# A change to a kernel

A Trainium2 kernel in raw Bass. Each change is traced through the code before it is run; then its result is given, and at the end why.

## The inputs

From the reference program:

~~~python
D_MODEL = 2048
BATCH = 1
SEQ = 512
DEPTH = 1
DEC_BATCH = 8
DEC_SEQ = 8
PAST_LEN = 4096
PAGE_SIZE = 128
HEAD_DIM = 128
N_Q_HEADS = 8
N_KV_HEADS = 2
ATTN_W = N_Q_HEADS * HEAD_DIM
KV_W = N_KV_HEADS * HEAD_DIM
LRU_W = D_MODEL // 2
N_LRU_BLOCKS = 8
LRU_BLOCK = LRU_W // N_LRU_BLOCKS
CONV_W = 4
LRU_C = 8.0
MIX_W = ATTN_W + LRU_W
IN_W = ATTN_W + 2 * KV_W + 2 * LRU_W
D_FF = 4 * D_MODEL
WINDOW = 128
ATTN_BLOCK = WINDOW
N_BUCKETS = 32
MAX_DISTANCE = 128
N_META = 16
EPS = 1e-6
kernel_name = "hymba_griffin_swa_sink_hybrid_step"
_drawn_inputs = setup_inputs
def setup_inputs(seed: int = 0) -> dict:
    key = jax.random.key(seed)
    ks = jax.random.split(key, 32)
    f32 = jnp.float32
    def nrm(k, shape, scale):
        return jax.random.normal(k, shape, f32) * scale
    kv_buf = min(WINDOW, PAST_LEN)
    u = jax.random.uniform(ks[15], (DEPTH, LRU_W), f32, 0.9, 0.999)
    a0 = u ** (1.0 / LRU_C)
    lru_lambda = jnp.log(a0) - jnp.log1p(-a0)
    return {
        "x_prompt": nrm(ks[0], (BATCH, SEQ, D_MODEL), 1.0),
        "x_sample": nrm(ks[1], (DEC_BATCH, DEC_SEQ, D_MODEL), 1.0),
        "cache_k_win": nrm(ks[2], (DEPTH, DEC_BATCH, kv_buf, N_KV_HEADS, HEAD_DIM), 1.0),
        "cache_v_win": nrm(ks[3], (DEPTH, DEC_BATCH, kv_buf, N_KV_HEADS, HEAD_DIM), 1.0),
        "state_conv": nrm(ks[4], (DEPTH, DEC_BATCH, CONV_W - 1, LRU_W), 1.0),
        "state_lru": nrm(ks[5], (DEPTH, DEC_BATCH, LRU_W), 0.5),
        "meta_tokens": nrm(ks[6], (N_META, D_MODEL), 1.0),
        "norm_mix_g": 1.0 + nrm(ks[7], (DEPTH, D_MODEL), 0.02),
        "w_in": nrm(ks[8], (DEPTH, D_MODEL, IN_W), D_MODEL ** -0.5),
        "conv_w": nrm(ks[9], (DEPTH, CONV_W, LRU_W), CONV_W ** -0.5),
        "conv_b": nrm(ks[10], (DEPTH, LRU_W), 0.01),
        "w_gate_a": nrm(ks[11], (DEPTH, N_LRU_BLOCKS, LRU_BLOCK, LRU_BLOCK), LRU_BLOCK ** -0.5),
        "b_gate_a": nrm(ks[12], (DEPTH, LRU_W), 0.01),
        "w_gate_x": nrm(ks[13], (DEPTH, N_LRU_BLOCKS, LRU_BLOCK, LRU_BLOCK), LRU_BLOCK ** -0.5),
        "b_gate_x": nrm(ks[14], (DEPTH, LRU_W), 0.01),
        "lru_lambda": lru_lambda,
        "attn_sinks": nrm(ks[16], (DEPTH, N_Q_HEADS), 1.0),
        "rel_bias": nrm(ks[17], (N_BUCKETS, N_Q_HEADS), 0.5),
        "attn_out_g": 1.0 + nrm(ks[18], (DEPTH, ATTN_W), 0.02),
        "rec_out_g": 1.0 + nrm(ks[19], (DEPTH, LRU_W), 0.02),
        "w_out": nrm(ks[20], (DEPTH, MIX_W, D_MODEL), MIX_W ** -0.5),
        "norm_mlp_g": 1.0 + nrm(ks[21], (DEPTH, D_MODEL), 0.02),
        "w_up": nrm(ks[22], (DEPTH, D_MODEL, D_FF), D_MODEL ** -0.5),
        "w_down": nrm(ks[23], (DEPTH, D_FF, D_MODEL), D_FF ** -0.5),
        "final_norm_g": 1.0 + nrm(ks[24], (D_MODEL,), 0.02),
    }
def setup_inputs(seed=0):
    import zlib
    import numpy as np
    out = dict(_drawn_inputs(seed))
    spreads = {}
    factors = {'b_gate_a': 24.069,
     'b_gate_x': 8.0,
     'attn_sinks': 8.0,
     'attn_out_g': 72.186,
     'rec_out_g': 68.452,
     'norm_mlp_g': 13.315,
     'final_norm_g': 22.616}
    for name, (base, spread) in spreads.items():
        noise = np.random.default_rng([zlib.crc32(name.encode()), seed]).standard_normal(out[name].shape)
        drawn = base * np.exp(spread * noise) if base else spread * noise
        out[name] = __import__('jax').numpy.asarray(drawn.astype(out[name].dtype))
    for name, factor in factors.items():
        out[name] = (out[name] * factor).astype(out[name].dtype)
    return out
~~~

## The kernel

This version passes the check below. Parts that the changes do not touch are left out, as marked.

~~~python
from contextlib import ExitStack
import numpy as np
import concourse.bass as bass
from concourse import mybir
F32 = mybir.dt.float32
F32R = mybir.dt.float32r
ALU = mybir.AluOpType
ACT = mybir.ActivationFunctionType
AX = mybir.AxisListType
P = 128
D_MODEL = 2048
SEQ = 512
META = 16
DEC_B = 8
DEC_T = 8
HEADS = 8
KV = 2
GQ = HEADS // KV
WINDOW = 128
LRU_W = 1024
NB = LRU_W // P
# ... lines 22 to 24 left out
BUCKETS = 32
# ... lines 26 to 28 left out
T = TP + TS
HALF = T // 2
TA = T - META
HA = TA // 2
KT = D_MODEL // P
# ... lines 34 to 41 left out
RING = 4
RAW = 2
SLABS_REC = 2 * NB * 2
SLABS_QKV = (HEADS + 2 * KV) * 2
SLABS_IN = SLABS_REC + SLABS_QKV
SLABS_OUT = KT * 2
FC = 8
CHUNKS = D_FF // P // FC
SLABS_CHUNK = FC * 2 + KT
S_OUT = SLABS_IN
# ... lines 52 to 58 stand in the diff
SCALE = 128 ** -0.5
MASKED = -1e30
GY = 384
GELU_C = float(np.sqrt(2.0 / np.pi))
GELU_K = 0.044715 ** 0.5
_COLS = [("g_mix", KT), ("conv_w", CONV_W * NB), ("conv_b", NB), ("b_a", NB), ("b_x", NB), ("lam", NB),
         ("g_att", HEADS), ("g_rec", NB), ("g_mlp", KT), ("g_fin", KT), ("sink_p", HEADS), ("sink_s", KV),
# ... lines 66 to 72 left out
UNITS = [("prompt", i, g) for g in range(KV) for i in range(SEQ // P)] + [("sample", i, g) for g in range(KV) for i in range(2)]
NU = len(UNITS)
# ... lines 75 to 81 left out
        self.eng, self.sem, self.base, self.k = eng, sem, 0, 0
# ... lines 83 to 90 left out
def hymba_layer(nc, weights, x_t, params, consts, rel_bias, onehot, gy_mask, w_gates, cache_kt, cache_v,
# ... lines 92 to 95 left out
    TILE = T * 4
# ... lines 97 to 101 left out
    def sb(name, shape, dt, offset):
        return nc.alloc_sbuf_tensor_at(name, [P] + shape, dt, offset=offset)
# ... lines 104 to 107 left out
    reg_h = region(KT * TILE)
    act_hi = sb("act_hi", [KT, T], F32R, reg_a)
    act_lo = sb("act_lo", [KT, T], F32R, reg_a + KT * TILE)
    w_raw = small("w_raw", [RAW, SLAB])
    w_hi = small("w_hi", [RING, SLAB_K, P], F32R)
    w_lo = small("w_lo", [RING, SLAB_K, P], F32R)
# ... lines 114 to 116 left out
    rb = small("rb", [T])
    acc = small("acc", [T])
    sq = small("sq", [2, T])
    conv_out = small("conv_out", [NB, 9, HIST])
    lru_out = small("lru_out", [NB, 1 + DEC_B])
    sp2 = small("sp2", [NB])
    spt = small("spt", [4, NB])
# ... lines 124 to 131 stand in the diff
    ident, ones = con[:, 0, :], con[:, 1, :]
    x_raw = sb("x_raw", [KT, T], F32, reg_x)
    h_res = sb("h_res", [KT, T], F32, reg_x)
    xp = sb("xp", [CONV_IN], F32, reg_x)
    LB = (CONV_IN * 4 + 31) // 32 * 32
    xc = sb("xc", [LT], F32, reg_x + LB)
    t_a = sb("t_a", [LT], F32, reg_x + 2 * LB)
    t_x = sb("t_x", [LT], F32, reg_x + 3 * LB)
    t_r = sb("t_r", [LT], F32, reg_x + 4 * LB)
    t_s = sb("t_s", [LT], F32, reg_x + 5 * LB)
    gel = sb("gel", [TA], F32, reg_x + 6 * LB)
# ... lines 143 to 146 left out
    v_tok = sb("v_tok", [6, KV, P], F32, at)
    bias_s = sb("bias_s", [2, KV, P + TS], F32, at + 6144)
    q_s = sb("q_s", [KV, 2 * P], F32, at + 6144 + 3072)
    bias_p = sb("bias_p", [HEADS, 2 * P], F32, at + 6144 + 3072 + 2048)
    assert 19456 + 8192 <= (KT - 2 * KV) * TILE and 9 * LB <= (KT - 2 * KV) * TILE
    rec = sb("rec", [NB, T], F32, reg_h)
    q = sb("q", [HEADS, T], F32, reg_h + NB * TILE)
    ck = sb("ck", [DEC_B, KV, P], F32, reg_a)
    cv = sb("cv", [DEC_B, KV, P], F32, reg_a + 8192)
    probs = [sb("probs0", [GQ, 2 * P], F32, at + 19456), sb("probs1", [GQ, 2 * P], F32, at + 19456 + 4096),
# ... lines 157 to 162 stand in the diff
    relb = sb("relb", [HEADS], F32, reg_h + NB * TILE + 4 * GY)
    gym = sb("gym", [GY], F32, reg_h + NB * TILE + 4 * GY + 32)
    gy = sb("gy", [GY], F32, reg_h + NB * TILE + 8 * GY + 32)
    ps = ctx.enter_context(nc.psum_tensor("ps", [P, 8, BANK], F32))
    def sem(name):
        return ctx.enter_context(nc.semaphore(name))
    raw_landed = [sem(f"raw_landed{i}") for i in range(RAW)]
    x_landed = [sem(f"x_landed{i}") for i in range(8)]
    h_landed = [sem(f"h_landed{i}") for i in range(4)]
    par_landed = sem("par_landed")
    con_landed = sem("con_landed")
    rel_landed = sem("rel_landed")
# ... lines 175 to 179 left out
    lo_ready = sem("lo_ready")
    slab_used = sem("slab_used")
    group_out = sem("group_out")
    xhi_ready = sem("xhi_ready")
    xlo_ready = sem("xlo_ready")
    x_squared = sem("x_squared")
    x_added = sem("x_added")
    sums_ready = sem("sums_ready")
    root_ready = sem("root_ready")
    var_ready = sem("var_ready")
    diag_ready = sem("diag_ready")
    spread_ready = sem("spread_ready")
    x_pool_summed = sem("x_pool_summed")
    sp_atanh = sem("sp_atanh")
    rb_ready = sem("rb_ready")
    gy_ps_ready = sem("gy_ps_ready")
    gy_ready = sem("gy_ready")
    sp_exp = sem("sp_exp")
    sp_ready = sem("sp_ready")
    hist_ready = sem("hist_ready")
# ... lines 200 to 212 left out
    rec_squared = sem("rec_squared")
    rec_added = sem("rec_added")
    rec_scaled = sem("rec_scaled")
# ... lines 216 to 221 left out
    probs_ready = sem("probs_ready")
    pt_ready = sem("pt_ready")
    pt_copied = sem("pt_copied")
# ... lines 225 to 231 stand in the diff
    hid_split = sem("hid_split")
    hid_ready = sem("hid_ready")
    y_ready = sem("y_ready")
    stored = sem("stored")
    dve_step = sem("dve_step")
    act_step = sem("act_step")
    pool_step = sem("pool_step")
    def col(name, i=0, n=1):
        a = COL[name][0]
        return par[:, a + i:a + i + n]
    def dcol(name, i):
        return par[:, bass.ds(i + COL[name][0], 1)]
    def acc_pair(b, width=HA):
        return ps[:, 2 * b:2 * b + 2, 0:width]
    def live(buf, k=None):
        return halves(buf[:, META:T] if k is None else buf[:, k, META:T])
    def live_at(flat, k):
        return flat[:, bass.ds(k * T + META, TA)]
# ... lines 250 to 254 left out
    h_f = h_res[:, :, :].rearrange("p k t -> p (k t)")
# ... lines 256 to 259 left out
    def halves(ap):
        return ap.rearrange("p (h n) -> p h n", h=2)
    block = ctx.enter_context(nc.Block())
    @block.sync
    def _(sp):
        def raw_load(i, slot, wait):
            if wait:
                sp.wait_ge(hi_ready, i * RAW + (slot - 1))
                sp.wait_ge(lo_ready, i * RAW + (slot - 1))
# ... lines 269 to 297 left out
    def _(pe):
        def products(slot, k, buf, hi, lo, kk, first, last, meta=False):
# ... lines 300 to 307 left out
        def slab(s, slot, buf, hi, lo, k0, first, last, ready=None, meta=False):
            pe.wait_ge(hi_ready, s + 1)
            pe.wait_ge(lo_ready, s + 1)
            for k in range(SLAB_K):
                if ready is not None:
                    ready(k)
                ins = products(slot, k, buf, hi, lo, k0 + k, first and k == 0, last and k == SLAB_K - 1, meta)
            ins.then_inc(slab_used, 1)
        def group(g, s, slot, buf, hi, lo, ready=None, wait=True, meta=False):
            if wait:
                pe.wait_ge(group_out, g - 1)
            slab(s, slot, buf, hi, lo, 0, True, False, ready, meta)
            slab(s + 1, slot + 1, buf, hi, lo, 8, False, True, None if ready is None else (lambda k: ready(8 + k)), meta)
        def token_sums(*parts, meta=False):
# ... lines 322 to 327 left out
            ins.then_inc(sums_ready, 1)
        def spread(n, meta=False):
            rest = T - (0 if meta else META) - BANK
            pe.wait_ge(diag_ready, n + 1)
            nc.tensor.matmul(ps[:, 5, :], ones, diag[:, 0:BANK], start=True, stop=True)
            nc.tensor.matmul(ps[:, 6, 0:rest], ones, diag[:, BANK:BANK + rest], start=True, stop=True)\
                .then_inc(spread_ready, 1)
        def xready(k):
            pe.wait_ge(xhi_ready, k + 1)
            pe.wait_ge(xlo_ready, k + 1)
        def gates(n):
# ... lines 339 to 341 left out
                for half in range(2):
                    ins = nc.tensor.matmul(ps[:, 4 + 2 * gi + half, 0:LH], gate_w[:, gi, :],
                                           xc[:, half * LH:(half + 1) * LH], start=True, stop=True)
# ... lines 345 to 355 stand in the diff
                    pe.wait_ge(hi_ready, s + 1)
                    pe.wait_ge(lo_ready, s + 1)
# ... lines 358 to 367 stand in the diff
        pe.wait_ge(gy_ready, 1)
        gates(0)
        slab(5, 1, 0, act_hi, act_lo, 8, False, True, meta=True)
        group(3, 6, 2, 1, act_hi, act_lo)
        gates(1)
        with pe.Fori(2, NB) as n:
            group(n * 2, n * 4, 0, 0, act_hi, act_lo, meta=True)
            group(n * 2 + 1, n * 4 + 2, 2, 1, act_hi, act_lo)
            gates(n)
# ... lines 377 to 382 stand in the diff
        pe.wait_ge(tanh_x, NB)
        for b in range(SEQ // P):
            for g in range(KV):
# ... lines 386 to 388 left out
        for g in range(KV):
            nc.tensor.transpose(ps[0:META, 6, g * P:(g + 1) * P], kv[:, KV + g, 0:META], ident)
        pe.wait_ge(var_ready, 2)
# ... lines 392 to 404 stand in the diff
        def scores(u):
            kind, i, g = UNITS[u]
            b0 = 4 + 2 * (u % 2)
# ... lines 408 to 437 left out
        def weighted(u):
# ... lines 439 to 441 left out
            if u >= 2:
                pe.wait_ge(o_copied, u - 1)
# ... lines 444 to 458 left out
        pe.wait_ge(group_out, G_OUT - 2)
# ... lines 460 to 463 left out
        pe.wait_ge(group_out, G_OUT - 1)
        for u in range(NU):
            turned(u)
            if u == 0:
                pe.wait_ge(group_out, G_OUT)
            if u + 3 == NU_PROMPT:
                pe.wait_ge(qs_ready, KV)
                pe.wait_ge(cache_landed, 32)
            if u + 3 < NU:
                scores(u + 3)
            weighted(u)
        def rec_ready_k(k):
            pe.wait_ge(xhi_ready, KT + k + 1)
            pe.wait_ge(xlo_ready, KT + k + 1)
        def att_ready_k(k):
# ... lines 479 to 496 stand in the diff
        def up_pair(g, s):
            group(g, s, 0, 0, act_hi, act_lo)
            group(g + 1, s + 2, 2, 1, act_hi, act_lo)
        def down_four(g, s, ready=None):
            for b in range(4):
                pe.wait_ge(group_out, g + b - 1)
                slab(s + b, b, b % 2, hid_hi, hid_lo, 0, True, True, ready if b == 0 else None)
        def chunk(c, first):
            if first:
                group(G_MLP, S_MLP, 0, 0, act_hi, act_lo, ready=hready)
                pe.wait_ge(h_added, KT)
                token_sums(acc)
                pe.wait_ge(group_out, G_MLP)
                slab(S_MLP + 2, 2, 1, act_hi, act_lo, 0, True, False)
# ... lines 511 to 521 left out
        pe.wait_ge(h_added, 2 * KT)
# ... lines 523 to 525 left out
    def _(act):
        step = Steps(act, act_step)
        def w_high(s, slot, free=True):
            act.wait_ge(raw_landed[slot % RAW], s * 8 + (16 - 8 * (slot % RAW)))
            if free:
                act.wait_ge(slab_used, s - (RING - 1))
            nc.scalar.activation(w_hi[:, slot, :, :], w_raw[:, slot % RAW, :].rearrange("p (k n) -> p k n", k=SLAB_K),
                                 ACT.Copy).then_inc(hi_ready, 1)
        def root(n):
            act.wait_ge(var_ready, n + 1)
            nc.scalar.activation(nrm[:, 0, :], nrm[:, 1, :], ACT.Sqrt).then_inc(root_ready, 1)
        act.wait_ge(sp_exp, 1)
        nc.scalar.activation(spt[:, 1, :], spt[:, 0, :], ACT.Exp).then_inc(sp_exp, 1)
        w_high(0, 0, False)
        for k in range(KT):
            if k % 2 == 0:
                act.wait_ge(x_landed[k // 2], 16)
            nc.scalar.activation(act_hi[:, k, :], x_raw[:, k, :], ACT.Copy, scale=col("g_mix", k))\
                .then_inc(xhi_ready, 1)
            if k in (0, 6, 9):
                w_high({0: 1, 6: 2, 9: 3}[k], {0: 1, 6: 2, 9: 3}[k], False)
            if k >= X_POOL:
                j = k - X_POOL
# ... lines 549 to 557 stand in the diff
            nc.scalar.activation(xc[:, :], xp[:, 0:LT], ACT.Identity, bias=dcol("conv_b", n),
                                 scale=dcol("conv_w", n)).then_inc(tap0_ready, 1)
        def square_rec(n):
            act.wait_ge(rec_ready, n + 1)
            act.wait_ge(rec_added, n)
            nc.scalar.activation(sq[:, 0, META:T], live_at(rec_f, n), ACT.Square).then_inc(rec_squared, 1)
        def gelu_and_gates(n):
            act.wait_ge(group_out, n * 2 + 2)
            nc.scalar.activation(gel_t[:, :], gel[:, :], ACT.Square, scale=GELU_K).then_inc(g_squared, 1)
            act.wait_ge(g_poly, n + 1)
            nc.scalar.activation(gel_t[:, :], gel_t[:, :], ACT.Tanh, scale=GELU_C).then_inc(g_tanh, 1)
        def gates(n):
            act.wait_ge(gates_ready, n + 1)
            nc.scalar.activation(t_a[:, :].rearrange("p (h n) -> p h n", h=2), ps[:, 4:6, 0:LH], ACT.Tanh,
                                 bias=half_b[:, 0, bass.ds(n, 1)], scale=0.5).then_inc(tanh_a, 1)
            nc.scalar.activation(t_x[:, :].rearrange("p (h n) -> p h n", h=2), ps[:, 6:8, 0:LH], ACT.Tanh,
                                 bias=half_b[:, 1, bass.ds(n, 1)], scale=0.5).then_inc(tanh_x, 1)
            act.wait_ge(tanh_a, n + 1)
            nc.scalar.activation(t_a[:, :], t_a[:, :], ACT.Tanh, bias=sp2[:, bass.ds(n, 1)],
# ... lines 577 to 589 stand in the diff
            high(7)
# ... lines 591 to 596 stand in the diff
        root(1)
        act.wait_ge(vt_ready, 1)
        nc.scalar.activation(v_tok[:, 1:5, :, :].rearrange("p b g d -> p (b g d)").rearrange("p (c n) -> p c n", c=2),
                             ps[:, 4:6, :], ACT.Copy).then_inc(v_copied, 1)
        nc.scalar.activation(v_tok[0:META, 0, :, :], ps[0:META, 6, 0:KV * P].rearrange("p (g d) -> p g d", g=KV),
                             ACT.Copy).then_inc(v_copied, 1)
        nc.scalar.activation(v_tok[0:TS, 5, :, :], ps[0:TS, 7, 0:KV * P].rearrange("p (g d) -> p g d", g=KV),
                             ACT.Copy).then_inc(v_copied, 1)
# ... lines 605 to 643 left out
        def pt_copy(u):
# ... lines 645 to 648 left out
            if kind == "prompt" and i > 0:
                nc.scalar.activation(probs_t[:, :, :, :], ps[:, 0:2, :].rearrange("p c (h n) -> p c h n", h=GQ),
                                     ACT.Copy).then_inc(pt_copied, 1)
            elif kind == "prompt":
                nc.scalar.activation(probs_t[0:META, 0, :, :], ps[0:META, 0, :].rearrange("p (h n) -> p h n", h=GQ),
                                     ACT.Copy).then_inc(act_step, 1)
                nc.scalar.activation(probs_t[:, 1, :, :], ps[:, 1, :].rearrange("p (h n) -> p h n", h=GQ),
                                     ACT.Copy).then_inc(pt_copied, 1)
            else:
                nc.scalar.activation(probs_t[:, 0, 0, :], ps[:, 0, 0:P], ACT.Copy).then_inc(act_step, 1)
                nc.scalar.activation(probs_t[0:TS, 1, 0, :], ps[0:TS, 1, 0:P], ACT.Copy).then_inc(pt_copied, 1)
# ... lines 660 to 667 left out
        act.wait_ge(rec_scaled, NB)
        for u in range(NU + 1):
            if 2 <= u < NU:
                exps(u)
            if u < NB:
                nc.scalar.activation(act_hi[:, 8 + u, META:T], rec[:, u, META:T], ACT.Copy).then_inc(xhi_ready, 1)
            if u >= 1:
                pt_copy(u - 1)
        act.wait_ge(s_ready, NU)
        act.wait_ge(o_ready, NU)
        act.wait_ge(negmax_ready, NU)
        act.wait_ge(stored, 16 * 5)
# ... lines 680 to 704 stand in the diff
            act.wait_ge(group_out, g + 1)
            nc.scalar.activation(mlp_b[:, META:T], mlp_a[:, META:T], ACT.Square).then_inc(square_ready, 1)
        def chunk(c, last):
            s = c * SLABS_CHUNK + S_MLP
            with act.Fori(0, FC // 2) as f:
                for b in range(2):
                    w_high(s + f * 4 + 4 + 2 * b, 2 * b)
                    w_high(s + f * 4 + 4 + 2 * b + 1, 2 * b + 1)
                    square_hid(c * G_CHUNK + f * 2 + (G_MLP + b))
# ... lines 714 to 717 left out
            else:
                for m in range(KT):
                    if m + 4 < KT:
                        w_high(SLABS - KT + m + 4, m % 4)
                    act.wait_ge(group_out, G_MLP + CHUNKS * G_CHUNK - KT + m + 1)
                    act.wait_ge(h_added, KT + m - 1)
                    nc.scalar.activation(sq[:, m % 2, META:T], h_res[:, m, META:T], ACT.Square).then_inc(h_squared, 1)
# ... lines 725 to 727 left out
        root(4)
    @block.gpsimd
    def _(pool):
        step = Steps(pool, pool_step)
        def w_low(s, slot, free=True):
            pool.wait_ge(raw_landed[slot % RAW], s * 8 + (16 - 8 * (slot % RAW)))
            pool.wait_ge(hi_ready, s + 1)
            if free:
# ... lines 736 to 749 stand in the diff
            if k == 0:
                g.tensor_tensor(mlp_a[:, :], x_raw[:, k, :], x_raw[:, k, :], ALU.mult).then_inc(x_pool_summed, 1)
            else:
                pool.wait_ge(x_pool_summed, k)
                step(g.tensor_tensor(mlp_b[:, :], x_raw[:, k, :], x_raw[:, k, :], ALU.mult))
                g.tensor_tensor(mlp_a[:, :], mlp_a[:, :], mlp_b[:, :], ALU.add).then_inc(x_pool_summed, 1)
        pool.wait_ge(lo_ready, 1)
# ... lines 757 to 762 stand in the diff
            square_x(k)
        def history(n):
            a = COL["hist"][0]
# ... lines 766 to 771 left out
        pool.wait_ge(xlo_ready, KT)
# ... lines 773 to 782 left out
        def add_rec(n, first):
            pool.wait_ge(rec_squared, n + 1)
            if first:
                pool.wait_ge(sums_ready, 1)
                nc.gpsimd.tensor_copy(acc[:, META:T], sq[:, 0, META:T]).then_inc(rec_added, 1)
            else:
                pool.wait_ge(rec_added, n)
                nc.gpsimd.tensor_tensor(acc[:, META:T], acc[:, META:T], sq[:, 0, META:T], ALU.add).then_inc(rec_added, 1)
        def rec_block(n, first):
            for i in (4, 5):
                w_low(n * 4 + i, i % RING)
            kept(n)
            history(n + 1)
            for i in (6, 7):
                w_low(n * 4 + i, i % RING)
            add_rec(n, first)
# ... lines 799 to 808 left out
        with pool.Fori(SLABS_REC // 4 + KV, SLABS_IN // 4) as j:
            for i in range(4):
                w_low(j * 4 + 4 + i, i)
        pool.wait_ge(group_out, G_OUT)
# ... lines 813 to 816 left out
        step.loop(pool_base + NB)
        pool.wait_ge(sums_ready, 2)
        for u in range(NU):
            if u < NB:
                pool.wait_ge(xhi_ready, KT + u + 1)
                nc.gpsimd.tensor_tensor(act_lo[:, 8 + u, META:T], rec[:, u, META:T], act_hi[:, 8 + u, META:T].bitcast(F32),
                                        ALU.subtract).then_inc(xlo_ready, 1)
            kind, i, g = UNITS[u]
            pool.wait_ge(o_copied, u + 1)
            if kind == "prompt":
                c0, n = META + i * P, P
            else:
                c0, n = TP + 32 * i, 32
            o = q[:, g * GQ:(g + 1) * GQ, c0:c0 + n]
            s = sq[:, 0, 0:GQ * n].rearrange("p (h n) -> p h n", h=GQ)
            step(nc.gpsimd.tensor_tensor(s, o, o, ALU.mult))
            step(nc.gpsimd.tensor_tensor(s[:, 0:2, :], s[:, 0:2, :], s[:, 2:4, :], ALU.add))
            if g == 0:
                nc.gpsimd.tensor_tensor(acc[:, c0:c0 + n], s[:, 0, :], s[:, 1, :], ALU.add).then_inc(o_added, 1)
            else:
# ... lines 837 to 856 stand in the diff
        for m in range(KT):
            if m + 4 < KT:
                w_low(SLABS - KT + m + 4, m % 4)
            pool.wait_ge(h_squared, KT + m + 1)
            if m == 0:
                pool.wait_ge(sums_ready, 4)
                nc.gpsimd.tensor_copy(acc[:, META:T], sq[:, 0, META:T]).then_inc(h_added, 1)
            else:
                pool.wait_ge(h_added, KT + m)
                nc.gpsimd.tensor_tensor(acc[:, META:T], acc[:, META:T], sq[:, m % 2, META:T], ALU.add).then_inc(h_added, 1)
    @block.vector
    def _(dve):
        step = Steps(dve, dve_step)
        v = nc.vector
        def rsqrt(n, width, dst, meta=False):
            c0 = 0 if meta else META
            rest = T - c0 - BANK
            var, r, a = nrm[:, 1, :], nrm[:, 2, :], nrm[:, 3, :]
            dve.wait_ge(sums_ready, n + 1)
            v.tensor_scalar(var, ps[:, 7, BANK - 8:BANK - 8 + NBLK], 1.0 / width, EPS, ALU.mult, ALU.add)\
                .then_inc(var_ready, 1)
            dve.wait_ge(var_ready, n + 1)
            dve.wait_ge(root_ready, n + 1)
            step(v.reciprocal(r, nrm[:, 0, :]))
            step(v.scalar_tensor_tensor(a, var, -0.5, r, ALU.mult, ALU.mult))
            step(v.tensor_tensor(a, a, r, ALU.mult))
            step(v.scalar_tensor_tensor(r, a, 1.5, r, ALU.add, ALU.mult))
            v.tensor_tensor(diag[:, BANK:BANK + rest], ident[:, P - rest:P], r[:, NBLK - 1:NBLK].to_broadcast([P, rest]),
                            ALU.mult).then_inc(dve_step, 1)
            step.k += 1
            v.tensor_tensor(diag[:, 0:BANK].rearrange("p (b n) -> p b n", n=P),
                            ident.rearrange("p (o n) -> p o n", o=1).to_broadcast([P, NBLK - 1, P]),
                            r[:, 0:NBLK - 1].rearrange("p (b o) -> p b o", o=1).to_broadcast([P, NBLK - 1, P]),
                            ALU.mult).then_inc(diag_ready, 1)
            dve.wait_ge(spread_ready, n + 1)
            v.tensor_copy(dst[:, c0 + BANK:T], ps[:, 6, 0:rest]).then_inc(dve_step, 1)
            step.k += 1
            v.tensor_copy(dst[:, c0:c0 + BANK], ps[:, 5, :]).then_inc(rb_ready, 1)
            step.wait()
            dve.wait_ge(rb_ready, n + 1)
        dve.wait_ge(par_landed, 16)
        step(v.tensor_scalar(spt[:, 2, :], col("lam", 0, NB), -1.0, None, ALU.mult))
        v.tensor_tensor(spt[:, 0, :], col("lam", 0, NB), spt[:, 2, :], ALU.min).then_inc(sp_exp, 1)
        v.tensor_scalar(half_b[:, 0, :], col("b_a", 0, NB), 0.5, None, ALU.mult).then_inc(dve_step, 1)
        v.tensor_scalar(half_b[:, 1, :], col("b_x", 0, NB), 0.5, None, ALU.mult).then_inc(dve_step, 1)
# ... lines 902 to 908 left out
        v.tensor_tensor(spt[:, 3, :], spt[:, 1, :], spt[:, 1, :], ALU.mult).then_inc(sp_atanh, 1)
        dve.wait_ge(hi_ready, 1)
        v.tensor_tensor(w_lo[:, 0, :, :], w_raw[:, 0, :].rearrange("p (k n) -> p k n", k=SLAB_K),
                        w_hi[:, 0, :, :].bitcast(F32), ALU.subtract).then_inc(lo_ready, 1)
        for k in range(KT):
            dve.wait_ge(xhi_ready, k + 1)
            v.scalar_tensor_tensor(act_lo[:, k, :], x_raw[:, k, :], col("g_mix", k), act_hi[:, k, :].bitcast(F32),
                                   ALU.mult, ALU.subtract).then_inc(xlo_ready, 1)
# ... lines 917 to 919 left out
            if j == 0:
                v.tensor_copy(acc[:, :], sq[:, 0, :]).then_inc(x_added, 1)
# ... lines 922 to 930 stand in the diff
            step.loop(n * STEPS_REC + first_base)
            dve.wait_ge(slab_used, n * 4 + 2)
            dve.wait_ge(hist_ready, n + 1)
            v.tensor_tensor(xp[:, HIST:HIST + HALF], ps[:, 0, 0:HALF], rb[:, 0:HALF], ALU.mult).then_inc(dve_step, 1)
            v.tensor_tensor(xp[:, HIST + HALF:HIST + TP], ps[:, 1, 0:TP - HALF], rb[:, HALF:TP], ALU.mult)\
                .then_inc(dve_step, 1)
            step.k += 2
            v.tensor_tensor(sample(xp, S0)[:, :, HIST:SEQ_S],
                            ps[:, 1, TP - HALF:HALF].rearrange("p (b t) -> p b t", b=DEC_B),
                            rb[:, TP:T].rearrange("p (b t) -> p b t", b=DEC_B), ALU.mult).then_inc(group_out, 1)
            dve.wait_ge(group_out, n * 2 + 1)
# ... lines 942 to 948 left out
            dve.wait_ge(slab_used, n * 4 + 4)
            v.tensor_tensor(halves(gel[:, :]), acc_pair(1), live(rb), ALU.mult).then_inc(group_out, 1)
            dve.wait_ge(g_squared, n + 1)
            v.scalar_tensor_tensor(gel_t[:, :], gel_t[:, :], 1.0, gel[:, :], ALU.add, ALU.mult).then_inc(g_poly, 1)
# ... lines 953 to 968 left out
            step(v.tensor_tensor_scan(hs[:, :], t_a[:, :], t_s[:, :], 0.0, ALU.mult, ALU.add))
# ... lines 970 to 975 left out
                gel[:, SEQ:TA].rearrange("p (b t) -> p b t", b=DEC_B), 0.5,
                sample(hs, TP)[:, :, HIST:SEQ_S], ALU.mult, ALU.mult).then_inc(rec_ready, 1)
            step.k += 3
            dve.wait_ge(rec_ready, n + 1)
            assert step.k == STEPS_REC, step.k
        with dve.Fori(0, NB) as n:
            rec_block(n)
        step.base, step.k = first_base + NB * STEPS_REC, 0
        with dve.Fori(0, KV) as j:
            for b in range(2):
# ... lines 986 to 996 stand in the diff
        dve.wait_ge(slab_used, SLABS_IN - 2)
        v.tensor_tensor(live(q, HEADS - 2), acc_pair(0), live(rb), ALU.mult).then_inc(group_out, 1)
        def unit_rows(u):
            kind, i, g = UNITS[u]
            return (keys_of(i)[1], slice(0, GQ)) if kind == "prompt" else (P + TS, slice(0, 1))
        def front(u):
# ... lines 1003 to 1006 left out
            if u == 2:
                dve.wait_ge(slab_used, SLABS_IN)
# ... lines 1009 to 1024 left out
            v.tensor_tensor(st[:, 2, hs_], sink, st[:, 0, hs_], ALU.subtract).then_inc(negmax_ready, 1)
# ... lines 1026 to 1039 left out
        def out(u):
            kind, i, g = UNITS[u]
            dve.wait_ge(o_ready, u + 1)
            if kind == "prompt":
                v.tensor_copy(q[:, g * GQ:(g + 1) * GQ, META + i * P:META + (i + 1) * P],
                              ps[:, 2 + u % 2, 0:GQ * P].rearrange("p (h n) -> p h n", h=GQ)).then_inc(o_copied, 1)
            else:
                c0 = TP + 32 * i
                v.tensor_copy(q[:, g * GQ:(g + 1) * GQ, c0:c0 + 32].rearrange("p h (b t) -> p b h t", b=4),
                              ps[:, 2 + u % 2, 0:P].rearrange("p (b h t) -> p b h t", b=4, h=GQ)).then_inc(o_copied, 1)
        dve.wait_ge(bias_landed, 16 * (1 + 4 * 2 * 2 * KV))
        for u in range(NU + 2):
            if u == 2:
                dve.wait_ge(slab_used, SLABS_IN)
                v.tensor_tensor(live(q, HEADS - 1), acc_pair(1), live(rb), ALU.mult).then_inc(group_out, 1)
            if u < NU:
                front(u)
            if 1 <= u <= NU:
                norm(u - 1)
            if u >= 2:
# ... lines 1060 to 1084 stand in the diff
                                   ALU.mult, ALU.subtract).then_inc(xlo_ready, 1)
        rsqrt(3, D_MODEL, rb)
        def chunk(c):
            with dve.Fori(0, FC // 2) as f:
                for b in range(2):
                    dve.wait_ge(slab_used, c * SLABS_CHUNK + f * 4 + (S_MLP + 2 * b + 2))
                    v.scalar_tensor_tensor(live(mlp_a), acc_pair(b), 0.0, live(rb), ALU.max, ALU.mult)\
                        .then_inc(group_out, 1)
                    dve.wait_ge(square_ready, c * FC + f * 2 + b + 1)
                    hi, lo = live_at(hid_hi_f, f * 2 + b), live_at(hid_lo_f, f * 2 + b)
                    v.tensor_copy(hi, mlp_b[:, META:T]).then_inc(hid_split, 1)
                    dve.wait_ge(hid_split, c * FC + f * 2 + b + 1)
                    v.tensor_tensor(lo, mlp_b[:, META:T], hi.bitcast(F32), ALU.subtract).then_inc(hid_ready, 1)
            with dve.Fori(0, KT // 2) as m:
                for b in range(2):
                    dve.wait_ge(slab_used, c * SLABS_CHUNK + m * 2 + (S_MLP + 2 * FC + b + 1))
                    tile = halves(live_at(h_f, m * 2 + b))
                    v.tensor_tensor(tile, acc_pair(b), tile, ALU.add).then_inc(group_out, 1)
# ... lines 1103 to 1205 left out
~~~

## The check

Each version is built for the chip and then run in the instruction-level simulator with its race detector on. The run must end, and the outputs must be finite and agree with the reference within bounds. A version can fail by a data race, a semaphore race, a deadlock, NaN or inf, wrong values, a read of memory that it has not written, or a refusal by the build. The simulator fills memory that was never written with NaN and refuses most reads of bytes that still belong to an earlier tile.

## Change 1, to the kernel above

~~~diff
--- before.py
+++ after.py
@@ -52,7 +52,7 @@
 S_MLP = SLABS_IN + SLABS_OUT
 SLABS = S_MLP + CHUNKS * SLABS_CHUNK
 G_OUT = 2 * NB + HEADS + 2 * KV
-G_MLP = G_OUT + KT
+G_MLP = G_OUT + 2 * KT
 G_CHUNK = FC + KT
 X_POOL = 5
 NBLK = 5
@@ -124,8 +124,8 @@
     half_b = small("half_b", [2, NB])
     mlp_a = small("mlp_a", [T])
     mlp_b = small("mlp_b", [T])
-    rn = mlp_a
     diag = mlp_b
+    rn_rec, rn_att = mlp_a, mlp_b
     nrm = small("nrm", [4, NBLK])
     stat = small("stat", [3, 6, GQ])
     assert top[0] <= nc.sbuf_usable_end, top[0] - nc.sbuf_usable_end
@@ -157,6 +157,7 @@
              sb("probs2", [GQ, 2 * P], F32, reg_a + KT * TILE)]
     probs_t = sb("probs_t", [2, GQ, P], F32, reg_a + KT * TILE + 4096)
     assert 16384 <= 8 * TILE
+    half_out = sb("half_out", [T], F32, reg_h)
     hid_hi = sb("hid_hi", [FC, T], F32R, reg_h)
     hid_lo = sb("hid_lo", [FC, T], F32R, reg_h + FC * TILE)
     oneh = sb("oneh", [GY], F32, reg_h + NB * TILE)
@@ -225,7 +226,8 @@
     o_ready = sem("o_ready")
     o_copied = sem("o_copied")
     o_added = sem("o_added")
-    att_scaled = sem("att_scaled")
+    h_half = sem("h_half")
+    h_ready = sem("h_ready")
     h_squared = sem("h_squared")
     h_added = sem("h_added")
     square_ready = sem("square_ready")
@@ -345,11 +347,16 @@
             ins.then_inc(gates_ready, 1)
         for k in range(KT):
             xready(k)
-            if k == KT - 2:
+            if k == KT - 1:
+                spread(0, meta=True)
+            if k == KT - 4:
                 pe.wait_ge(con_landed, 16)
                 pe.wait_ge(x_added, KT - X_POOL)
                 pe.wait_ge(x_pool_summed, X_POOL)
                 token_sums(acc, mlp_a, meta=True)
+                pe.wait_ge(rel_landed, 48)
+                nc.tensor.matmul(ps[0:HEADS, 4, 0:GY], relb[0:BUCKETS, :], oneh[0:BUCKETS, :],
+                                 start=True, stop=True).then_inc(gy_ps_ready, 1)
             for b in range(2):
                 s = k // SLAB_K * 2 + b
                 if k % SLAB_K == 0:
@@ -358,10 +365,6 @@
                 ins = products(s, k % SLAB_K, b, act_hi, act_lo, k, k == 0, k == KT - 1, b == 0)
                 if k % SLAB_K == SLAB_K - 1:
                     ins.then_inc(slab_used, 1)
-        pe.wait_ge(rel_landed, 48)
-        nc.tensor.matmul(ps[0:HEADS, 4, 0:GY], relb[0:BUCKETS, :], oneh[0:BUCKETS, :],
-                         start=True, stop=True).then_inc(gy_ps_ready, 1)
-        spread(0, meta=True)
         pe.wait_ge(group_out, 1)
         slab(4, 0, 0, act_hi, act_lo, 0, True, False, meta=True)
         pe.wait_ge(rb_ready, 1)
@@ -377,6 +380,9 @@
         with pe.Fori(0, KV) as j:
             group(j * 2 + 2 * NB, j * 4 + SLABS_REC, 0, 0, act_hi, act_lo, meta=True)
             group(j * 2 + 2 * NB + 1, j * 4 + SLABS_REC + 2, 2, 1, act_hi, act_lo, meta=True)
+        g0, s0 = 2 * NB + 2 * KV, SLABS_REC + 4 * KV
+        pe.wait_ge(group_out, g0 - 1)
+        slab(s0, 0, 0, act_hi, act_lo, 0, True, False)
         pe.wait_ge(rec_added, NB)
         token_sums(acc)
         pe.wait_ge(group_out, 2 * NB + 2 * KV)
@@ -392,13 +398,12 @@
         for g in range(KV):
             ins = nc.tensor.transpose(ps[0:TS, 7, g * P:(g + 1) * P], kv[:, KV + g, TP:T], ident)
         ins.then_inc(vt_ready, 1)
-        g0, s0 = 2 * NB + 2 * KV, SLABS_REC + 4 * KV
-        pe.wait_ge(group_out, g0 - 1)
-        slab(s0, 0, 0, act_hi, act_lo, 0, True, False)
+        slab(s0 + 1, 1, 0, act_hi, act_lo, 8, False, True)
+        pe.wait_ge(group_out, g0)
+        slab(s0 + 2, 2, 1, act_hi, act_lo, 0, True, False)
         pe.wait_ge(v_copied, 3)
         spread(1)
-        slab(s0 + 1, 1, 0, act_hi, act_lo, 8, False, True)
-        group(g0 + 1, s0 + 2, 2, 1, act_hi, act_lo)
+        slab(s0 + 3, 3, 1, act_hi, act_lo, 8, False, True)
         with pe.Fori(KV + 1, KV + HEADS // 2 - 1) as j:
             group(j * 2 + 2 * NB, j * 4 + SLABS_REC, 0, 0, act_hi, act_lo)
             group(j * 2 + 2 * NB + 1, j * 4 + SLABS_REC + 2, 2, 1, act_hi, act_lo)
@@ -479,18 +484,19 @@
             pe.wait_ge(xhi_ready, KT + 8 + k + 1)
             pe.wait_ge(xlo_ready, KT + 8 + k + 1)
         pe.wait_ge(pt_copied, NU)
-        slab(S_OUT, 0, 0, act_hi, act_lo, 8, True, False, rec_ready_k)
+        slab(S_OUT, 0, 0, act_hi, act_lo, 8, True, True, rec_ready_k)
         pe.wait_ge(o_added, NU)
         token_sums(acc)
         pe.wait_ge(o_copied, NU)
-        slab(S_OUT + 1, 1, 1, act_hi, act_lo, 8, True, False, lambda k: spread(2) if k == 4 else None)
-        slab(S_OUT + 2, 2, 0, act_hi, act_lo, 0, False, True, att_ready_k)
-        slab(S_OUT + 3, 3, 1, act_hi, act_lo, 0, False, True)
+        slab(S_OUT + 1, 1, 1, act_hi, act_lo, 8, True, True)
+        spread(2)
+        for b in range(2):
+            pe.wait_ge(group_out, G_OUT + b + 1)
+            slab(S_OUT + 2 + b, 2 + b, b, act_hi, act_lo, 0, True, True, att_ready_k if b == 0 else None)
         with pe.Fori(1, KT // 2) as j:
-            for b in range(2):
-                pe.wait_ge(group_out, j * 2 + G_OUT + b - 1)
-                slab(j * 4 + S_OUT + 2 * b, 2 * b, b, act_hi, act_lo, 8, True, False)
-                slab(j * 4 + S_OUT + 2 * b + 1, 2 * b + 1, b, act_hi, act_lo, 0, False, True)
+            for b in range(4):
+                pe.wait_ge(group_out, j * 4 + G_OUT + b - 1)
+                slab(j * 4 + S_OUT + b, b, b % 2, act_hi, act_lo, 8 - 8 * (b % 2), True, True)
         def hready(k):
             pe.wait_ge(xhi_ready, 2 * KT + k + 1)
             pe.wait_ge(xlo_ready, 2 * KT + k + 1)
@@ -549,9 +555,11 @@
                 if j >= 2:
                     act.wait_ge(x_added, j - 1)
                 nc.scalar.activation(sq[:, j % 2, :], x_raw[:, k, :], ACT.Square).then_inc(x_squared, 1)
-        root(0)
         act.wait_ge(gy_ready, 1)
         act.dma_start(gy_dram.ap(), gy[0:HEADS, :].rearrange("h (o y) -> h o y", o=1).to_broadcast([HEADS, P, GY])).then_inc(gy_stored, 16)
+        w_high(4, 0)
+        w_high(5, 1)
+        root(0)
         def tap0(n):
             act.wait_ge(group_out, n * 2 + 1)
             act.wait_ge(hist_ready, n + 1)
@@ -577,13 +585,12 @@
                                  scale=sp2[:, bass.ds(n, 1)]).then_inc(tau_ready, 1)
             act.wait_ge(tau_ready, n + 1)
             nc.scalar.activation(t_s[:, :], t_a[:, :], ACT.Sqrt).then_inc(sqrt_ready, 1)
-        with act.Fori(0, NB) as n:
-            s = n * 4
-            act.wait_ge(sp_ready, 1)
+        def rec_block(n):
             def high(i):
-                w_high(s + i, i % RING)
-            high(4)
-            high(5)
+                w_high(n * 4 + i, i % RING)
+            if not isinstance(n, int):
+                high(4)
+                high(5)
             tap0(n)
             high(6)
             gelu_and_gates(n)
@@ -591,6 +598,10 @@
             gates(n)
             act.dma_start(gate_w[:, :, :], w_gates[n + 1]).then_inc(gate_landed, 16)
             square_rec(n)
+        act.wait_ge(sp_ready, 1)
+        rec_block(0)
+        with act.Fori(1, NB) as n:
+            rec_block(n)
         with act.Fori(SLABS_REC // 4, SLABS_REC // 4 + KV) as j:
             for i in range(4):
                 w_high(j * 4 + 4 + i, i)
@@ -680,25 +691,35 @@
         x_v = x_t.rearrange("(k p) t -> p k t", p=P)
         for i in range(4):
             act.dma_start(h_res[:, 4 * i:4 * i + 4, META:T], x_v[:, 4 * i:4 * i + 4, META:T]).then_inc(h_landed[i], 16)
+        act.wait_ge(o_copied, NU)
+        for k in range(HEADS):
+            nc.scalar.activation(act_hi[:, k, META:T], q[:, k, META:T], ACT.Copy, scale=col("g_att", k)).then_inc(xhi_ready, 1)
         root(2)
-        for k in range(HEADS):
-            act.wait_ge(att_scaled, k + 1)
-            nc.scalar.activation(act_hi[:, k, META:T], q[:, k, META:T], ACT.Copy).then_inc(xhi_ready, 1)
-        def high_and_square(j):
+        def square_h(m, slot):
+            act.wait_ge(h_ready, m + 1)
+            if isinstance(m, int) and m < 2:
+                nc.scalar.activation(sq[:, m, META:T], h_res[:, m, META:T], ACT.Square).then_inc(h_squared, 1)
+            else:
+                act.wait_ge(h_added, m - 1)
+                nc.scalar.activation(sq[:, slot, META:T], live_at(h_f, m), ACT.Square).then_inc(h_squared, 1)
+        for b in range(3):
+            w_high(S_OUT + 4 + b, b)
+        square_h(0, 0)
+        w_high(S_OUT + 7, 3)
+        square_h(1, 1)
+        with act.Fori(1, KT // 2 - 1) as j:
             for b in range(2):
                 w_high(j * 4 + S_OUT + 4 + 2 * b, 2 * b)
-                w_high(j * 4 + S_OUT + 4 + 2 * b + 1, 2 * b + 1)
-                act.wait_ge(group_out, j * 2 + G_OUT + b + 1)
-                if isinstance(j, int) and j == 0:
-                    nc.scalar.activation(sq[:, b, META:T], h_res[:, b, META:T], ACT.Square).then_inc(h_squared, 1)
-                else:
-                    act.wait_ge(h_added, j * 2 + b - 1)
-                    nc.scalar.activation(sq[:, b, META:T], live_at(h_f, j * 2 + b), ACT.Square)\
-                        .then_inc(h_squared, 1)
-        high_and_square(0)
-        with act.Fori(1, KT // 2) as j:
-            high_and_square(j)
+                w_high(j * 4 + S_OUT + 5 + 2 * b, 2 * b + 1)
+                square_h(j * 2 + b, b)
+        w_high(S_MLP, 0)
+        w_high(S_MLP + 1, 1)
+        square_h(KT - 2, 0)
+        w_high(S_MLP + 2, 2)
+        w_high(S_MLP + 3, 3)
         for k in range(KT):
+            if k == 3:
+                square_h(KT - 1, 1)
             nc.scalar.activation(act_hi[:, k, META:T], h_res[:, k, META:T], ACT.Copy, scale=col("g_mlp", k)).then_inc(xhi_ready, 1)
         root(3)
         def square_hid(g):
@@ -736,14 +757,7 @@
                 pool.wait_ge(slab_used, s - (RING - 1))
             nc.gpsimd.tensor_tensor(w_lo[:, slot, :, :], w_raw[:, slot % RAW, :].rearrange("p (k n) -> p k n", k=SLAB_K),
                                     w_hi[:, slot, :, :].bitcast(F32), ALU.subtract).then_inc(lo_ready, 1)
-        pool.wait_ge(sp_atanh, 1)
         g = nc.gpsimd
-        for d in (15, 13, 11, 9, 7, 5, 3, 1):
-            step(g.tensor_tensor(spt[:, 0, :], spt[:, 0, :], spt[:, 3, :], ALU.mult))
-            step(g.tensor_scalar(spt[:, 0, :], spt[:, 0, :], 1.0 / d, None, ALU.add))
-        step(g.tensor_tensor(spt[:, 0, :], spt[:, 0, :], spt[:, 1, :], ALU.mult))
-        step(g.tensor_scalar(spt[:, 0, :], spt[:, 0, :], 4.0, None, ALU.mult))
-        g.tensor_tensor(sp2[:, :], spt[:, 0, :], spt[:, 2, :], ALU.add).then_inc(sp_ready, 1)
         def square_x(k):
             if k % 2 == 0:
                 pool.wait_ge(x_landed[k // 2], 16)
@@ -757,6 +771,13 @@
         w_low(1, 1, False)
         square_x(0)
         square_x(1)
+        pool.wait_ge(sp_atanh, 1)
+        for d in (15, 13, 11, 9, 7, 5, 3, 1):
+            step(g.tensor_tensor(spt[:, 0, :], spt[:, 0, :], spt[:, 3, :], ALU.mult))
+            step(g.tensor_scalar(spt[:, 0, :], spt[:, 0, :], 1.0 / d, None, ALU.add))
+        step(g.tensor_tensor(spt[:, 0, :], spt[:, 0, :], spt[:, 1, :], ALU.mult))
+        step(g.tensor_scalar(spt[:, 0, :], spt[:, 0, :], 4.0, None, ALU.mult))
+        g.tensor_tensor(sp2[:, :], spt[:, 0, :], spt[:, 2, :], ALU.add).then_inc(sp_ready, 1)
         w_low(2, 2, False)
         w_low(3, 3, False)
         for k in range(2, X_POOL):
@@ -837,20 +858,30 @@
                 step(nc.gpsimd.tensor_tensor(s[:, 0, :], s[:, 0, :], s[:, 1, :], ALU.add))
                 nc.gpsimd.tensor_tensor(acc[:, c0:c0 + n], acc[:, c0:c0 + n], s[:, 0, :], ALU.add).then_inc(o_added, 1)
             pool.wait_ge(o_added, u + 1)
-        def low_and_add(j):
+        def add_h(m, slot):
+            pool.wait_ge(h_squared, m + 1)
+            if isinstance(m, int) and m == 0:
+                pool.wait_ge(sums_ready, 3)
+                nc.gpsimd.tensor_copy(acc[:, META:T], sq[:, 0, META:T]).then_inc(h_added, 1)
+            else:
+                pool.wait_ge(h_added, m)
+                nc.gpsimd.tensor_tensor(acc[:, META:T], acc[:, META:T], sq[:, slot, META:T], ALU.add).then_inc(h_added, 1)
+        for b in range(3):
+            w_low(S_OUT + 4 + b, b)
+        add_h(0, 0)
+        w_low(S_OUT + 7, 3)
+        add_h(1, 1)
+        with pool.Fori(1, KT // 2 - 1) as j:
             for b in range(2):
                 w_low(j * 4 + S_OUT + 4 + 2 * b, 2 * b)
-                w_low(j * 4 + S_OUT + 4 + 2 * b + 1, 2 * b + 1)
-                pool.wait_ge(h_squared, j * 2 + b + 1)
-                if isinstance(j, int) and b == 0:
-                    pool.wait_ge(sums_ready, 3)
-                    nc.gpsimd.tensor_copy(acc[:, META:T], sq[:, 0, META:T]).then_inc(h_added, 1)
-                else:
-                    pool.wait_ge(h_added, j * 2 + b)
-                    nc.gpsimd.tensor_tensor(acc[:, META:T], acc[:, META:T], sq[:, b, META:T], ALU.add).then_inc(h_added, 1)
-        low_and_add(0)
-        with pool.Fori(1, KT // 2) as j:
-            low_and_add(j)
+                w_low(j * 4 + S_OUT + 5 + 2 * b, 2 * b + 1)
+                add_h(j * 2 + b, b)
+        w_low(S_MLP, 0)
+        w_low(S_MLP + 1, 1)
+        add_h(KT - 2, 0)
+        w_low(S_MLP + 2, 2)
+        w_low(S_MLP + 3, 3)
+        add_h(KT - 1, 1)
         with pool.Fori(S_MLP // 4, (SLABS - KT) // 4) as j:
             for i in range(4):
                 w_low(j * 4 + 4 + i, i)
@@ -922,9 +953,9 @@
             elif j > 0:
                 dve.wait_ge(x_added, j)
                 v.tensor_tensor(acc[:, :], acc[:, :], sq[:, j % 2, :], ALU.add).then_inc(x_added, 1)
-        rsqrt(0, D_MODEL, rb, True)
         dve.wait_ge(gy_ps_ready, 1)
         v.tensor_tensor(gy[0:HEADS, :], ps[0:HEADS, 4, 0:GY], gym[0:HEADS, :], ALU.add).then_inc(gy_ready, 1)
+        rsqrt(0, D_MODEL, rb, True)
         STEPS_REC = 18
         first_base = step.k
         def rec_block(n):
@@ -986,11 +1017,16 @@
                 dve.wait_ge(slab_used, j * 4 + SLABS_REC + 2 * b + 2)
                 v.tensor_tensor(halves(kv_f[:, bass.ds((j * 2 + b) * T, T)]), acc_pair(b, HALF),
                                 halves(rb[:, :]), ALU.mult).then_inc(group_out, 1)
-        rsqrt(1, LRU_W, rn)
         with dve.Fori(0, NB) as n:
             tile = live_at(rec_f, n)
-            v.scalar_tensor_tensor(tile, tile, dcol("g_rec", n), rn[:, META:T], ALU.mult, ALU.mult).then_inc(rec_scaled, 1)
-        with dve.Fori(0, HEADS // 2 - 1) as j:
+            dve.wait_ge(rec_squared, n + 1)
+            v.tensor_scalar(tile, tile, dcol("g_rec", n), None, ALU.mult).then_inc(rec_scaled, 1)
+        dve.wait_ge(slab_used, SLABS_REC + 4 * KV + 2)
+        v.tensor_tensor(live(q, 0), acc_pair(0), live(rb), ALU.mult).then_inc(group_out, 1)
+        rsqrt(1, LRU_W, rn_rec)
+        dve.wait_ge(slab_used, SLABS_REC + 4 * KV + 4)
+        v.tensor_tensor(live(q, 1), acc_pair(1), live(rb), ALU.mult).then_inc(group_out, 1)
+        with dve.Fori(1, HEADS // 2 - 1) as j:
             for b in range(2):
                 dve.wait_ge(slab_used, j * 4 + SLABS_REC + 4 * KV + 2 * b + 2)
                 v.tensor_tensor(halves(live_at(q_f, j * 2 + b)), acc_pair(b), live(rb), ALU.mult).then_inc(group_out, 1)
@@ -1060,25 +1096,39 @@
                 if u == 2 + NU_PROMPT:
                     dve.wait_ge(qs_ready, KV)
                 out(u - 2)
-        rsqrt(2, LRU_W, rn)
-        v.scalar_tensor_tensor(q[:, 0, META:T], q[:, 0, META:T], col("g_att", 0), rn[:, META:T], ALU.mult, ALU.mult).then_inc(att_scaled, 1)
         for k in range(HEADS):
-            if k + 1 < HEADS:
-                v.scalar_tensor_tensor(q[:, k + 1, META:T], q[:, k + 1, META:T], col("g_att", k + 1), rn[:, META:T], ALU.mult, ALU.mult)\
-                    .then_inc(att_scaled, 1)
-            dve.wait_ge(att_scaled, k + 1)
             dve.wait_ge(xhi_ready, KT + NB + k + 1)
-            v.tensor_tensor(act_lo[:, k, META:T], q[:, k, META:T], act_hi[:, k, META:T].bitcast(F32), ALU.subtract).then_inc(xlo_ready, 1)
-        for i in range(4):
+            v.scalar_tensor_tensor(act_lo[:, k, META:T], q[:, k, META:T], col("g_att", k), act_hi[:, k, META:T].bitcast(F32),
+                                   ALU.mult, ALU.subtract).then_inc(xlo_ready, 1)
+        def add_half(i, buf, tile, rn, done):
+            dve.wait_ge(slab_used, i + (S_OUT + 1))
+            v.tensor_tensor(live(half_out), acc_pair(buf), live(rn), ALU.mult).then_inc(group_out, 1)
+            dve.wait_ge(group_out, i + (G_OUT + 1))
+            v.tensor_tensor(tile, tile, half_out[:, META:T], ALU.add).then_inc(done, 1)
+        def h_tile(m):
+            return live_at(h_f, m)
+        dve.wait_ge(xlo_ready, KT + NB + HEADS)
+        dve.wait_ge(h_landed[0], 16)
+        add_half(0, 0, h_tile(0), rn_rec, h_half)
+        rsqrt(2, LRU_W, rn_att)
+        dve.wait_ge(h_half, 1)
+        add_half(1, 1, h_tile(1), rn_rec, h_half)
+        for b in range(2):
+            dve.wait_ge(h_half, 2)
+            if b == 1:
+                dve.wait_ge(h_ready, 1)
+            add_half(2 + b, b, h_tile(b), rn_att, h_ready)
+        for i in range(1, 4):
             dve.wait_ge(h_landed[i], 16)
-        for b in range(2):
-            dve.wait_ge(slab_used, S_OUT + 3 + b)
-            v.tensor_tensor(live(h_res, b), acc_pair(b), live(h_res, b), ALU.add).then_inc(group_out, 1)
+        def add_tile(m, i):
+            dve.wait_ge(h_ready, m)
+            add_half(i, 0, h_tile(m), rn_rec, h_half)
+            dve.wait_ge(h_half, m + 1)
+            add_half(i + 1, 1, h_tile(m), rn_att, h_ready)
         with dve.Fori(1, KT // 2) as j:
             for b in range(2):
-                dve.wait_ge(slab_used, j * 4 + S_OUT + 2 * b + 2)
-                tile = halves(live_at(h_f, j * 2 + b))
-                v.tensor_tensor(tile, acc_pair(b), tile, ALU.add).then_inc(group_out, 1)
+                add_tile(j * 2 + b, j * 4 + 2 * b)
+        dve.wait_ge(h_ready, KT)
         for k in range(KT):
             dve.wait_ge(xhi_ready, 2 * KT + k + 1)
             v.scalar_tensor_tensor(act_lo[:, k, META:T], h_res[:, k, META:T], col("g_mlp", k), act_hi[:, k, META:T].bitcast(F32),
~~~

### Trace

1. The hunks, in order.
- Constants: `G_MLP = G_OUT + 2 * KT`, so group_out counts 32 output half-groups.
- Aliases: `rn_rec, rn_att = mlp_a, mlp_b`, while `diag = mlp_b` stays. `half_out` is placed at reg_h, over `rec[0]` and `hid_hi[0]`.
- Semaphores: `att_scaled` goes; `h_half` and `h_ready` come.
- PE start: `token_sums` moves to k=12, the gy matmul (bank 4) follows it, and `spread(0)` (banks 5, 6) moves to the top of k=15.
- PE q phase: slab s0 moves before the rec `token_sums`. Slabs s0+1 and s0+2 follow the transposes, and `spread(1)` comes before slab s0+3.
- PE output: every slab is its own start/stop group, with a group_out wait for each.
- ACT: `w_high(4)` and `w_high(5)` precede `root(0)`. `rec_block(0)` is peeled. att_hi is taken with scale g_att. `square_h` waits on h_ready.
- Pool: the softplus chain moves after `square_x(1)`; `add_h` is new.
- DVE: gy precedes `rsqrt(0)`. rec is scaled by g_rec only. q(0) is evacuated before `rsqrt(1)` and q(1) after it. `add_half` and `add_tile` are new.

2. Can PE stall for good at k=12? It waits x_added 11 and x_pool_summed 5. ACT's x loop waits on x_landed, x_added and `w_high(..., False)`, none of which comes from PE. Pool's softplus waits sp_atanh, which DVE increments before its x loop. Both counts arrive. The gy matmul raises gy_ps_ready, DVE makes gy, and ACT passes gy_ready.

3. Does ACT reach `root(0)`? `w_high(4, 0)` waits slab_used 4-3=1 and raw_landed[0] 4*8+16=48. `w_high(5, 1)` waits slab_used 2 and raw_landed[1] 48. PE makes slab_used 2 at k=7, and the raw slots come free after slabs 2 and 3 are split. `root(0)` then runs, DVE makes diag_ready 1, and PE passes `spread(0)` at k=15.

4. What did the old place of `spread(0)` order? In k=0..15 bank pair 0 takes slab 0 (k 0-7) and slab 2 (k 8-15); slab 2 raises slab_used to 3 at k=15, b=0. DVE's `rec_block(0)` waits only `slab_used, n * 4 + 2` = 2, plus hist_ready 1, and then reads `ps[:, 0, 0:HALF]`. Before the change, `spread_ready` 1 came after the whole loop and covered the rest. Now spread_ready 1 is raised ahead of k=15's products into banks 0 and 1. PE completes matmuls in program order, so spread_ready says nothing about later ones. On the printed lines, DVE's read is not ordered after the last products of group 0. DVE first copies banks 6 and 5, so those products may be finished in practice. The body of `history` and the pool lines around it are left out, so whether hist_ready carries an edge cannot be read.

5. Group 1 of the first block: DVE waits slab_used 4, which is all of k=15 for b=1. That one is covered.

6. The q phase on PE. SLABS_REC=32, KV=2, NB=8, so g0=20 and s0=40. The KV loop uses slabs 32..39, so slab_used is 40. PE then waits group_out 19, which DVE gives from its kv evacuations, and runs slab 40: slab_used becomes 41. It waits rec_added 8, does `token_sums(acc)` (sums_ready 2), waits group_out 20, transposes into banks 4-6, and then meets the unchanged `pe.wait_ge(var_ready, 2)`. This guards bank 7, which holds the token sums until DVE has read them. Only after it come the transposes into `ps[0:TS, 7, ...]`, vt_ready, and `slab(s0 + 1, 1, ...)`, slab 41.

7. The same stretch on DVE. After the kv evacuations (group_out 20), the rec scaling loop waits `rec_squared, n + 1`, 1 to 8; ACT supplies these from `square_rec`. Then comes `dve.wait_ge(slab_used, SLABS_REC + 4 * KV + 2)`, which is 32+8+2=42, ahead of the q(0) evacuation. Only after that comes `rsqrt(1, LRU_W, rn_rec)`, whose first instruction increments var_ready.

8. Can slab_used reach 42 without `rsqrt(1)`? Its increments are one per slab, all on PE in program order. Slabs 0..40 give 41, and the 42nd is slab 41, behind `var_ready, 2`.

9. Can var_ready reach 2 otherwise? The printed increment is in `rsqrt`, once a call. `rsqrt(0)` gives 1 and `rsqrt(1)` gives 2; ACT's `root` only waits on it. The matching waits `var_ready, n + 1` inside `rsqrt` fit one increment per call, so no hidden one is to be supposed. PE waits for DVE's `rsqrt(1)`, and DVE waits for PE's slab 41.

10. Was this cycle absent before? The old DVE called `rsqrt(1)` straight after the kv evacuations, needing only sums_ready 2 and root_ready 2. The old q evacuations came after it. The new q(0) evacuation in front of `rsqrt(1)` creates the cycle. ACT does not break it: `root(1)` waits var_ready 2, and v_copied waits vt_ready behind the PE wait. Pool splits weights there and does not break it either.

11. Remaining places, briefly. Does rn_att in the diag buffer clash? `rsqrt(2)` writes dst only after spread_ready 3, when PE has read diag. `rsqrt(3)` rewrites diag after `dve.wait_ge(h_ready, KT)`. rn_rec in mlp_a has no printed writer between `rsqrt(1)` and the MLP.

12. Does half_out destroy rec[0]? `add_half(0)` follows `xlo_ready, KT + NB + HEADS` = 32, which includes Pool's reads of rec; those also imply ACT's xhi copies. hid_hi is written only after `rsqrt(3)`.

13. Output counts: slab S_OUT+i gives slab_used S_OUT+i+1, and `add_half(i)` waits exactly that. For j=1, PE waits group_out G_OUT+3+b, freeing the pair used two groups before. At j=7, i reaches 31 and group_out ends at G_OUT+32=G_MLP. Both halves are scaled by their own rn before they enter h, so the algebra holds. att_lo is q*g_att - hi, matching att_hi.

14. `square_h(1, 1)` waits h_ready 2, and `w_high(S_OUT+7, 3)` waits slab_used S_OUT+4, which PE gives once group_out G_OUT+2 is in. No second cycle appears there.

15. Weighing. Two faults stand. The early read of bank 0 comes sooner in program time, but its showing depends on how the unordered pair is judged when slab_used may already stand above 2, and on hidden history lines. The cycle between `pe.wait_ge(var_ready, 2)` and DVE's wait for slab_used 42 is closed on printed lines and holds on every schedule: slab_used stays at 41 and var_ready at 1. The forecast is a hang in the q phase, with a data race on bank 0 as the main alternative.

Verdict before the run: it deadlocks (chance of passing: 2 in 100).

### Result

The version failed with a data race.

~~~text
PsumBankConflict: PSUM bank conflict (core 0): DVE READ(ps) and the earlier PE WRITE(ps) both use PSUM bank 0, partitions 0-31, and nothing orders them: the earlier instruction is PE instruction #198 and engine DVE is only synchronized with PE instructions through #193.
Prior Instruction I-427 :  PE Matmult out=[dt.float32@ps_set:[[4096, 128], [1, 296]]] in=[dt.float32r@act_hi_49_set+8880:[[9472, 128], [1, 296]], dt.float32r@w_lo_53_set+2944:[[4096, 128], [1, 128]]] start_tensor_calc=False stop_tensor_calc=True tile_size=(128, 128) tile_position=(0, 0) 
Current Instruction I-5816 : DVE TensorTensor wait:S[hist_ready]>=R[DVE_tmp_5813] out=[dt.float32@xp_71_set+3:[[619, 128], [1, 296]]] in=[dt.float32@ps_set:[[4096, 128], [1, 296]], dt.float32@rb_57_set:[[592, 128], [1, 296]]] op=AluOpType.mult  update:S[dve_step]++1
~~~

## Trying a fix

Step 4 found it: PE #198 (act_hi+8880, k=15; w_lo+2944, slot 2) is slab 2's last product; DVE is synchronized through #193, so I-5816 needs slab_used 3. Steps 7-10's hang needs slab 41 before var_ready 2. DVE's xlo_ready increments also lost their order after Pool's.

~~~diff
--- before.py
+++ after.py
@@ -395,9 +395,9 @@
         for g in range(KV):
             nc.tensor.transpose(ps[0:META, 6, g * P:(g + 1) * P], kv[:, KV + g, 0:META], ident)
+        slab(s0 + 1, 1, 0, act_hi, act_lo, 8, False, True)
         pe.wait_ge(var_ready, 2)
         for g in range(KV):
             ins = nc.tensor.transpose(ps[0:TS, 7, g * P:(g + 1) * P], kv[:, KV + g, TP:T], ident)
         ins.then_inc(vt_ready, 1)
-        slab(s0 + 1, 1, 0, act_hi, act_lo, 8, False, True)
         pe.wait_ge(group_out, g0)
         slab(s0 + 2, 2, 1, act_hi, act_lo, 0, True, False)
@@ -957,4 +957,5 @@
         v.tensor_tensor(gy[0:HEADS, :], ps[0:HEADS, 4, 0:GY], gym[0:HEADS, :], ALU.add).then_inc(gy_ready, 1)
         rsqrt(0, D_MODEL, rb, True)
+        dve.wait_ge(slab_used, 3)
         STEPS_REC = 18
         first_base = step.k
@@ -1097,4 +1098,5 @@
                     dve.wait_ge(qs_ready, KV)
                 out(u - 2)
+        dve.wait_ge(xlo_ready, KT + NB)
         for k in range(HEADS):
             dve.wait_ge(xhi_ready, KT + NB + k + 1)
~~~

Count 3 includes slab 2's last product, and PE reaches it without group_out. Slab 41, now ahead of the var_ready wait, lets slab_used reach 42, so DVE evacuates q(0) and enters rsqrt(1). Waiting for xlo_ready 24 puts DVE's eight increments after Pool's. The weights for slab 41 are split before root(1) on ACT; the matching Pool lines are left out, and a further lost edge there is the main risk. Chance of passing: 77 in 100.

The patched version passed the check.

The run confirms that the patched version is ordered and ends; it was not run on a chip. The patch cures the bank 0 race. No hunk was run alone, so the slab 41 move and the `xlo_ready` wait are not proven separately. That wait gives up overlap of DVE's att_lo work with Pool's last rec tiles. "slab 2's last product" is its last into bank 0; bank 1 takes the other half.

## Why change 1 failed

The deciding rule, from the Trainium skill's page "PSUM — Partial Sum Buffer", is that a PE write and a VectorE read of one bank and quadrant must be ordered. Before the change, `spread_ready` 1 came after the whole opening loop and protected these lines. The hazard is real on a chip: overlap raises `PSUM_COLLISION`, and an early read takes a partial sum. Whether timing would make them overlap was not run.

The trace in hindsight. Step 4 found exactly this pair. Step 15 ranked it wrongly: "its showing depends on how the unordered pair is judged when slab_used may already stand above 2". A wait for 2 proves only 2, whatever the value happens to be. This pair is met in `rec_block(0)`, long before the q phase, so it should have come first.

The cycle of steps 6 to 10 follows from the printed waits, but the failing run stopped before it. The patched version removes it together with the race, so no run shows the hang itself. Step 10 leaves out that the old `rsqrt(1)` also waited for `spread_ready` 2, which PE gave after `var_ready` 2; the cycle in the new order does not depend on this.

No step visited `rec_ready_k`. Pool's rec parts and DVE's att parts both raise `xlo_ready`. Before the change the att part came after `rsqrt(2)`, whose sums PE makes after its waits in `slab(S_OUT, ...)`. Without that, DVE's increments could likely meet PE's wait for Pool's tiles, a semaphore race that no run showed. In the patched version they are ordered after all of Pool's.

Step 1 also overstates the output phase: slabs S_OUT and S_OUT+1 have no `group_out` wait of their own and rest on earlier waits. Step 12's total of 32 holds, but it says nothing about these intermediate counts.

To carry over. When a producer that carried a completion edge is moved ahead of work that the edge covered, recount what each remaining wait proves about that work. Rank an unordered pair by where it is met, not by whether timing would usually hide it.
